# A change to a kernel

A Trainium2 kernel in Tile. Each change is traced through the code before it is run; then its result is given, and at the end why.

## The inputs

From the reference program:

~~~python
D_MODEL = 1024
BATCH = 1
SEQ = 512
DEPTH = 1
GRID_W = 64
HEAD_DIM = 64
NA_HEADS = 8
NA_KH_MAX = 8
NA_KW = 16
NA_QBLK = 16
NA_BAND = 2 * NA_KW
NA_W = NA_HEADS * HEAD_DIM
GQA_HEADS = 8
GQA_KV_HEADS = 2
GQA_QBLK = 128
ROPE_THETA = 10000.0
GQA_Q_W = GQA_HEADS * HEAD_DIM
GQA_KV_W = GQA_KV_HEADS * HEAD_DIM
MEM_TOKENS = 256
MEM_HEADS = 4
MEM_HEAD_DIM = 128
MEM_W = MEM_HEADS * MEM_HEAD_DIM
N_BRANCH = 3
BRANCH_WIDTH = 512
GATE_W = N_BRANCH * D_MODEL
IN_W = 3 * NA_W + GQA_Q_W + 2 * GQA_KV_W + MEM_W + GATE_W
N_EXPERTS = 16
EC_CAPACITY_FACTOR = 2
D_FF_EXPERT = 1024
LN_EPS = 1e-5
RMS_EPS = 1e-6
DN_ALPHA = (2 * DEPTH) ** 0.25
DN_BETA = (8 * DEPTH) ** -0.25
NEG_INF = -1e30
kernel_name = "hybrid_natten_gqa_mem_ec_moe_deepnorm"
_drawn_inputs = setup_inputs
def setup_inputs(seed: int = 0) -> dict:
    key = jax.random.key(seed)
    ks = jax.random.split(key, 20)
    def nrm(k, shape, scale):
        return jax.random.normal(k, shape, jnp.float32) * scale
    return {
        "x": nrm(ks[0], (BATCH, SEQ, D_MODEL), 1.0),
        "mem": nrm(ks[1], (BATCH, MEM_TOKENS, D_MODEL), 1.0),
        "w_in": nrm(ks[2], (DEPTH, D_MODEL, IN_W), D_MODEL ** -0.5),
        "b_gate": nrm(ks[3], (DEPTH, GATE_W), 0.1),
        "na_rpb": nrm(ks[4], (DEPTH, NA_HEADS, 2 * NA_KH_MAX - 1, 2 * NA_KW - 1), 0.05),
        "gqa_q_gain": 1.0 + nrm(ks[5], (DEPTH, HEAD_DIM), 0.1),
        "gqa_k_gain": 1.0 + nrm(ks[6], (DEPTH, HEAD_DIM), 0.1),
        "w_mem_kv": nrm(ks[7], (DEPTH, D_MODEL, 2 * MEM_W), D_MODEL ** -0.5),
        "w_branch": nrm(ks[8], (DEPTH, N_BRANCH, BRANCH_WIDTH, D_MODEL), BRANCH_WIDTH ** -0.5),
        "w_out": nrm(ks[9], (DEPTH, D_MODEL, D_MODEL), D_MODEL ** -0.5 * DN_BETA),
        "ln1_g": 1.0 + nrm(ks[10], (DEPTH, D_MODEL), 0.1),
        "ln1_b": nrm(ks[11], (DEPTH, D_MODEL), 0.02),
        "w_router": nrm(ks[12], (DEPTH, D_MODEL, N_EXPERTS), D_MODEL ** -0.5),
        "w_gate_up": nrm(ks[13], (DEPTH, N_EXPERTS, D_MODEL, 2 * D_FF_EXPERT), D_MODEL ** -0.5),
        "w_down": nrm(ks[14], (DEPTH, N_EXPERTS, D_FF_EXPERT, D_MODEL), D_FF_EXPERT ** -0.5 * DN_BETA),
        "ln2_g": 1.0 + nrm(ks[15], (DEPTH, D_MODEL), 0.1),
        "ln2_b": nrm(ks[16], (DEPTH, D_MODEL), 0.02),
    }
def setup_inputs(seed=0):
    import zlib
    import numpy as np
    out = dict(_drawn_inputs(seed))
    spreads = {}
    factors = {'b_gate': 8.0,
     'na_rpb': 26.693,
     'gqa_q_gain': 8.0,
     'gqa_k_gain': 8.0,
     'ln1_b': 2.799,
     'ln2_b': 2.869}
    for name, (base, spread) in spreads.items():
        noise = np.random.default_rng([zlib.crc32(name.encode()), seed]).standard_normal(out[name].shape)
        drawn = base * np.exp(spread * noise) if base else spread * noise
        out[name] = __import__('jax').numpy.asarray(drawn.astype(out[name].dtype))
    for name, factor in factors.items():
        out[name] = (out[name] * factor).astype(out[name].dtype)
    return out
~~~

## The kernel

This version passes the check below. Parts that the changes do not touch are left out, as marked.

~~~python
import math
from contextlib import ExitStack
import concourse.bass as bass
import concourse.tile as tile
from concourse import mybir
from concourse.masks import make_identity
from concourse._compat import with_exitstack
F32 = mybir.dt.float32
F32R = mybir.dt.float32r
F16 = mybir.dt.float16
I32 = mybir.dt.int32
AF = mybir.ActivationFunctionType
# ... lines 13 to 15 left out
P = 128
D = 1024
S = 512
KD = 8
# ... lines 20 to 28 left out
RING = (("Q2", 2), ("Q1", 2), ("Q5", 2), ("Q7", 2), ("Q4", 2), ("Q3", 2), ("Q6", 2), ("raw", 1), ("Q9", 2), ("VS", 1),
        ("G1", 2), ("M", 2))
# ... lines 31 to 37 left out
def _blocks():
    order = []
    for e in range(NEXP):
# ... lines 41 to 43 left out
        order += [("gu", e, k) for k in range(lead(e), KD)]
    order += [("dn", NEXP - 1, k) for k in range(4)]
    blocks, i, r = [], 0, 0
    while i < len(order):
# ... lines 48 to 56 left out
        if r == 0:
            blocks.insert([t for t, _, _ in blocks].index("raw") + 1, ("X", 0, order[i:i + 1]))
# ... lines 59 to 62 left out
def layer_kernel(ctx: ExitStack, tc: tile.TileContext, xt, xn, first0, wu, bgate, rpb, gains, wrt,
# ... lines 64 to 74 left out
    def R(tag, shape, name, dt=F32, bufs=None):
        return rp.tile(shape, dt, name=name, tag=tag, bufs=bufs)
# ... lines 77 to 81 left out
    def hi_lo(hi, lo, src, ref=None):
        nc.scalar.copy(hi, src)
        hi = hi if ref is None else ref
        nc.vector.tensor_tensor(lo, src, hi.bitcast(F32), op=ALU.subtract)
    def rsqrt(y, v, hv, a):
        nc.vector.tensor_scalar(y.bitcast(I32), v.bitcast(I32), -0.5, RSQRT_SEED, op0=ALU.mult, op1=ALU.add)
        nc.vector.tensor_scalar(hv, v, -0.5, None, op0=ALU.mult)
        for _ in range(3):
            nc.vector.tensor_tensor(a, y, y, op=ALU.mult)
            nc.vector.tensor_tensor(a, a, hv, op=ALU.mult)
            nc.vector.scalar_tensor_tensor(y, a, 1.5, y, op0=ALU.add, op1=ALU.mult)
    def rsqrt_col(var, scale):
        v, hv, y, a = (small([P, 1], n) for n in ("rq_v", "rq_h", "rq_y", "rq_a"))
        nc.gpsimd.tensor_scalar(v, var, scale, LN_EPS, op0=ALU.mult, op1=ALU.add)
        nc.gpsimd.tensor_scalar(hv, v, -0.5, None, op0=ALU.mult)
        nc.gpsimd.tensor_scalar(y.bitcast(I32), v.bitcast(I32), -0.5, RSQRT_SEED, op0=ALU.mult, op1=ALU.add)
        for _ in range(3):
            nc.gpsimd.tensor_scalar(a, y, hv, y, op0=ALU.mult, op1=ALU.mult)
            nc.gpsimd.tensor_scalar(y, a, 1.5, y, op0=ALU.add, op1=ALU.mult)
        return y
    twins = {}
    att = []
    def twin(tag):
        if tag not in twins:
            if tag == "raw":
                t = R("raw", [P, 2, 1024], "raw_twin")
            else:
                if not att:
                    att.append(R("Q7", [P, 4, 1024], "att_twin"))
                t = att[0][:, 0:2] if tag == "P" else att[0][:, 2:4]
            twins[tag] = [t, 0]
        t = twins[tag]
        t[1] += 1
        return t[0][:, (t[1] - 1) % 2]
    los = R("Q9", [P, 4, 1024], "los", F32R)
    NV = 30
    wide_v = []
    def home(i):
        if NV + 2 <= i < NV + 4:
            if not wide_v:
                wide_v.append(R("Q3", [P, 4, 1024], "whl_v", F32R))
            j = 2 * (i - NV - 2)
            return wide_v[0][:, j], wide_v[0][:, j + 1]
        i = (i - 2 * (i >= NV + 4) - NV) % 3
        return los[:, 3] if i == 2 else R("hi", [P, 1024], f"whi{i}", F32R, bufs=2), los[:, i]
    class Stream:
        AHEAD_DMA = 2
        def __init__(self):
            self.nd = 0
            self.ns = 0
            self.used = 0
            self.raw = {}
            self.hl = {}
        def _dma(self):
            i = self.nd
            if 2 <= i < 10:
                if i in (2, 6):
                    self.wide = R("Q4" if i == 2 else "Q5", [P, 4, 1024], f"raw{i}")
                t = self.wide[:, (i - 2) % 4]
            else:
                t = twin("raw")
            nc.sync.dma_start(t, wu[i])
            self.raw[i] = t
            self.nd += 1
            for f in after.pop(i, ()):
                f()
        def _split(self):
            i = self.ns
            if i >= self.nd:
                self._dma()
            raw = self.raw.pop(i)
            if i == N_UNITS - 1:
                both = R("VS", [P, 2, 1024], "wlast", F32R)
                hi, lo = both[:, 0], both[:, 1]
            else:
                hi, lo = home(i)
            hi_lo(hi, lo, raw)
            self.hl[i] = (hi, lo)
            self.ns += 1
        def prefetch(self, n=2):
            while self.ns < min(N_UNITS, self.used + n):
                self._split()
            while self.nd < min(N_UNITS, self.ns + self.AHEAD_DMA):
                self._dma()
        def take(self, n=1):
            while self.ns < self.used + n:
                self._split()
            r = [self.hl.pop(self.used + j) for j in range(n)]
            self.used += n
# ... lines 171 to 186 stand in the diff
    xl = R("G1", [P, KD, S], "xl", F32R)
# ... lines 188 to 211 stand in the diff
    nc.sync.dma_start(csn_t, csn)
    gain_t = consts[:, 256:384].rearrange("p (a d) -> p a d", a=2)
    nc.sync.dma_start(gain_t, bass.AP(tensor=gains.tensor, offset=gains.offset, ap=[[0, P], [64, 2], [1, 64]]))
    nc.gpsimd.tensor_scalar(gain_t[:, 0], gain_t[:, 0], 0.125, None, op0=ALU.mult)
    mask_t = consts[:, 384:480].rearrange("p (a d) -> p a d", a=3)
    nc.sync.dma_start(mask_t, nmask)
    bg_t = consts[:, 480:504]
    nc.sync.dma_start(bg_t, bgate)
    nc.gpsimd.tensor_scalar(bg_t, bg_t, 0.5, None, op0=ALU.mult)
    iota_t = cp.tile([P, CAP], F32, name="iota_t")
    nc.sync.dma_start(iota_t, iota)
    wr_t = cp.tile([P, KD, NEXP], F32, name="wr_t")
    nc.sync.dma_start(wr_t, wrt)
    lnT = cp.tile([P, 5, KD], F32, name="lnT")
    nc.sync.dma_start(lnT[:, :2], lnt)
    gb_s, gb_c, gb_t = (cp.tile([15, n], F32, name="gb_" + k)[:, :1] for k, n in (("s", 1), ("c", 1), ("t", 33)))
    pairs = cp.tile([P, 2, 64], F32, name="pairs")
    gsel = cp.tile([15, 4], F32R, name="gsel")
    nc.vector.tensor_reduce(gb_s, ident[:15, 9:15], axis=AX.X, op=ALU.add)
    nc.vector.tensor_scalar(gb_c, gb_s, -2.0, 1.0, op0=ALU.mult, op1=ALU.add)
    for i, (a, b) in enumerate(((7, 13), (8, 14), (0, 9))):
        nc.vector.tensor_tensor(gsel[:, i:i + 1], ident[:15, a:a + 1], ident[:15, b:b + 1], op=ALU.add)
    nc.vector.tensor_tensor(gb_t, ident[:15, 3:4], ident[:15, 11:12], op=ALU.add)
    nc.vector.tensor_tensor(gsel[:, 2:3], gsel[:, 2:3].bitcast(F32), gb_t, op=ALU.add)
    nc.vector.tensor_tensor(gb_t, ident[:15, 1:2], ident[:15, 10:11], op=ALU.add)
    for i in (4, 12):
        nc.vector.tensor_tensor(gsel[:, 3:4] if i == 12 else gb_t, gb_t, ident[:15, i:i + 1], op=ALU.add)
    gT = cp.tile([P, KD], F32, name="gT")
    nc.gpsimd.tensor_scalar(gT, lnT[:, 0], 1.0 / X_SCALE, None, op0=ALU.mult)
    def t_piece(acc, whi, wlo, rh, rl, nk):
        for k in range(nk):
            w_h, w_l = whi(k), wlo(k)
            nc.tensor.matmul(acc, w_h, rh[:, k], start=(k == 0), stop=False)
            nc.tensor.matmul(acc, w_h, rl[:, k], start=False, stop=False)
            nc.tensor.matmul(acc, w_l, rh[:, k], start=False, stop=(k == nk - 1))
    def t_unit(acc, u, rh, rl, low_last=False):
        h = u[0].rearrange("p (k c) -> p k c", k=KD)
        lo = u[1].rearrange("p (k c) -> p k c", k=KD)
        if low_last:
            for k in range(KD):
                nc.tensor.matmul(acc, h[:, k], rh[:, k], start=(k == 0), stop=False)
                nc.tensor.matmul(acc, h[:, k], rl[:, k], start=False, stop=False)
            for k in range(KD):
                nc.tensor.matmul(acc, lo[:, k], rh[:, k], start=False, stop=(k == KD - 1))
            return
        t_piece(acc, lambda k: h[:, k], lambda k: lo[:, k], rh, rl, KD)
    def n_chunk(acc, us, ah, al, m, hooks={}):
        c = slice(m * P, (m + 1) * P)
        for k in range(KD):
            hooks.get(k, lambda: None)()
            h = us[k // 4][0].rearrange("p (k c) -> p k c", k=4)[:, k % 4]
            lo = us[k // 4][1].rearrange("p (k c) -> p k c", k=4)[:, k % 4]
            nc.tensor.matmul(acc, ah[:, k, c], h, start=(k == 0), stop=False)
            nc.tensor.matmul(acc, ah[:, k, c], lo, start=False, stop=False)
            nc.tensor.matmul(acc, al[:, k, c], h, start=False, stop=(k == KD - 1))
    def wide_part(acc, u, kp, ah, al, m):
        c = slice(m * P, (m + 1) * P)
        h, lo = (x.rearrange("p (k c) -> p k c", k=2) for x in u)
        for k in range(2):
            kk = 2 * kp + k
# ... lines 272 to 290 stand in the diff
        ST["A5"] = zz[:, 0:2]
        ST["A6"] = zz[:, 2:4]
        mk = ST["A5"][:, 0].rearrange("p (h t) -> p h t", h=4)
        mv = ST["A6"][:, 0].rearrange("p (m f) -> p m f", m=2)
        qm = R("Q2", [P, 4, S], "qmT")
        ST.update(mkT=mk, mv=mv, qmT=qm)
        def k_item(h):
# ... lines 298 to 309 stand in the diff
            u, = ws.take()
            ws.prefetch()
            acc = PB("mm", f"qm{h}")
            t_unit(acc, u, xh, xl)
            yield
# ... lines 315 to 333 stand in the diff
    def rope_stages(q, zs, nh, which):
        n = NT * nh
        z = zs.rearrange("p m (h f) -> p (m h) f", f=64)
        sqf, t = ST["rope"]
        sq = sqf[:, :n * 64].rearrange("p (g f) -> p g f", f=64)
        t = t[:, :n * 64]
        zr = ST["zr"][:, q % 2, :n * 64]
        ss = small([P, n], f"ss{n}", bufs=1)
        rs = small([P, n], f"rs{n}", bufs=1)
        def s1():
            nc.scalar.activation(sq, z, AF.Square)
        def s2():
            nc.vector.tensor_reduce(ss, sq, axis=AX.X, op=ALU.add)
            nc.vector.tensor_scalar(ss, ss, 1.0 / 64.0, RMS_EPS, op0=ALU.mult, op1=ALU.add)
            rsqrt(rs, ss, small([P, n], f"sh{n}", bufs=1), small([P, n], f"sa{n}", bufs=1))
        def s3():
            nc.vector.tensor_tensor(z, z, rs[:, :, None].to_broadcast([P, n, 64]), op=ALU.mult)
            nc.vector.tensor_tensor(z, z, gain_t[:, which, None, :].to_broadcast([P, n, 64]), op=ALU.mult)
        def s4():
            z2 = zs.rearrange("p m (h i two) -> p m h i two", i=32, two=2)
            u2 = sqf[:, :n * 64].rearrange("p (m h i two) -> p m h i two", m=NT, i=32, two=2)
            t2 = t.rearrange("p (m h i two) -> p m h i two", m=NT, i=32, two=2)
            d2 = zr.rearrange("p (m h i two) -> p m h i two", m=NT, i=32, two=2)
            cb = csn_t[:, :, 0, None, :].to_broadcast([P, NT, nh, 32])
            sb = csn_t[:, :, 1, None, :].to_broadcast([P, NT, nh, 32])
            for i in range(2):
                nc.gpsimd.tensor_tensor(t2[:, :, :, :, i], z2[:, :, :, :, i], cb, op=ALU.mult)
                nc.gpsimd.tensor_tensor(u2[:, :, :, :, i], z2[:, :, :, :, 1 - i], sb, op=ALU.mult)
            for i, op in enumerate((ALU.subtract, ALU.add)):
                nc.gpsimd.tensor_tensor(d2[:, :, :, :, i], t2[:, :, :, :, i], u2[:, :, :, :, i], op=op)
        def heads_T(pair):
            tp = PB("mm", f"rT{q}{pair}", (P, NT, P))
            zc = zr.rearrange("p (m c) -> p m c", m=NT)
            for m in range(NT):
                nc.tensor.transpose(tp[:, m], zc[:, m, pair * P:(pair + 1) * P], ident)
            return tp.rearrange("p m c -> p (m c)")
        def sk():
            tp = heads_T(0)
            for g in range(2):
                src = tp[g * 64:g * 64 + 64]
                for o in (0, 64):
                    nc.scalar.copy(khh[o:o + 64, g], src)
                for o in (0, 64):
                    nc.vector.tensor_tensor(klo[o:o + 64, g], src, khh[o:o + 64, g].bitcast(F32), op=ALU.subtract)
        def sq_(pair):
            hp = 2 * (q - 1) + pair
            tp = heads_T(pair)
            for h in range(2):
                src = tp[h * 64:h * 64 + 64]
                d = ST["qs"][hp // 2][:, 2 * (hp % 2) + h]
                hb = 64 * (hp // 2)
                lb = 64 - hb
                nc.scalar.copy(d[hb:hb + 64], src)
                nc.vector.tensor_tensor(d[lb:lb + 64], src, d[hb:hb + 64].bitcast(F32), op=ALU.subtract)
        khh, klo = ST["khh"], ST["klo"]
        if which:
            return [s1, s2, s3, s4, sk]
        return [s1, s2, s3, s4, lambda: sq_(0), lambda: sq_(1)]
    def g_gqa():
        kk = R("Q6", [P, 4, S], "kk", F32R)
        qs = R("Q4", [P, 8, S], "qs", F32R)
        ST["b01"] = b01 = R("Q5", [P, 4, 1024], "ropevg")
        b1t = b01[:, 2:4]
        vg = b1t[:, 0, :512].rearrange("p (m f) -> p m f", m=NT)
        ST.update(khh=kk[:, 0:2], klo=kk[:, 2:4], vg=vg, qs=(qs[:, 0:4], qs[:, 4:8]),
                  rope=(vs_t[:, 0], b1t[:, 1]), zr=b01[:, 0:2])
        rope = []
        for q in range(3):
            us = ws.take(2)
            zs = ST["A5" if q % 2 else "A6"][:, 1, :512 if q == 0 else 1024].rearrange("p (m c) -> p m c", m=NT)
            for m in range(NT):
                acc = PB("mm", f"gq{q}{m}")
                n_chunk(acc[:, :256], us, xh, xl, m)
                ws.prefetch(2 if m == NT - 1 else 1)
                yield
                if q == 0:
                    nc.scalar.copy(zs[:, m], acc[:, :P])
                    nc.scalar.copy(vg[:, m], acc[:, P:256])
                else:
                    nc.scalar.copy(zs[:, m], acc[:, :256])
# ... lines 414 to 417 left out
    def g_na_v():
        v = ST["b01"][:, 0:2].rearrange("p a (b f) -> p (a b) f", f=S)
        ST["v_na"] = v
        us = ws.take(4)
        ws.prefetch(0)
        for m in range(NT):
            acc = PB("mm", f"nv{m}")
            for kp in range(4):
                wide_part(acc, us[kp], kp, xh, xl, m)
                if kp == 1 and m:
                    ws.prefetch((0, 1, 1, 2)[m])
                if kp % 2:
                    yield
# ... lines 431 to 435 left out
    def gate_piece(g, j, dst):
        u, = ws.take()
        ws.prefetch()
        acc = PB("mm", f"gate{g}{j}")
        t_unit(acc, u, xh, xl)
        return lambda: nc.scalar.activation(dst, acc, AF.Tanh, bias=bg_t[:, g * 8 + j:g * 8 + j + 1], scale=0.5)
    def proj_piece(u, jj, yh, yl, nm):
        acc = PB("mm", nm)
        h = u[0].rearrange("p (k c) -> p k c", k=4)[:, :, jj * P:(jj + 1) * P]
        lo = u[1].rearrange("p (k c) -> p k c", k=4)[:, :, jj * P:(jj + 1) * P]
        t_piece(acc, lambda k: h[:, k], lambda k: lo[:, k], yh, yl, 4)
        return acc
    def g_branch(g, first, pre=None):
        if first:
            ST["macc"] = R("M", [P, KD, S], "macc")
        macc = ST["macc"]
        for jp in range(4):
            th = []
            for jj in range(2):
# ... lines 455 to 457 left out
                yield
                ev()
            u, = ws.take()
            ws.prefetch()
            for jj in range(2):
                j = 2 * jp + jj
                acc = proj_piece(u, jj, *ST[f"y{g}"], f"pr{g}{j}")
                yield
                if first:
# ... lines 467 to 471 left out
            if pre:
                yield from pre(jp)
    def g_na_qk(hp):
# ... lines 475 to 478 left out
        for i in range(2):
            u, = ws.take()
            ws.prefetch()
            acc = PB("mm", f"nqk{hp}{i}")
            t_unit(acc, u, xh, xl)
            yield
# ... lines 485 to 499 left out
    def g_na_gates():
        sg = R("Q4", [P, KD, S], "sg")
        ST["sg"] = sg
        for j in range(8):
            ev = gate_piece(0, j, sg[:, j])
            yield
# ... lines 506 to 511 left out
    class MemUnit:
# ... lines 513 to 529 left out
        def T(self):
            self.t = PB("T", f"mt{self.hp}{self.m}", (P, 4, P))
            for i in range(4):
                nc.tensor.transpose(self.t[:, i], self.p[:, i // 2, (i % 2) * P:(i % 2 + 1) * P], ident)
# ... lines 534 to 543 left out
        def yev(self):
            yh, yl = ST["y2"]
            d = (slice(None), slice(2 * self.hp, 2 * self.hp + 2), slice(self.m * P, (self.m + 1) * P))
            hi_lo(yh[d], yl[d], self.y)
    class GqaUnit:
# ... lines 549 to 570 left out
        def T(self):
            self.t = []
            for h in range(2):
                t = PB("T", f"gt{self.hp}{self.m}{h}", (P, 4, P))
                for kc in range(4):
                    nc.tensor.transpose(t[:, kc], self.p[:, h, kc * P:(kc + 1) * P], ident)
# ... lines 577 to 588 left out
        def yev(self):
            yh, yl = ST["y1"]
            d = (slice(None), self.hp, slice(self.m * P, (self.m + 1) * P))
            hi_lo(yh[d], yl[d], self.y[:, :P])
# ... lines 593 to 612 left out
    class NaUnit:
# ... lines 614 to 617 left out
        def S(self):
            self.s = [PB("S", f"ns{self.id}{h}", (P, 2, 256)) for h in range(2)]
# ... lines 620 to 644 left out
        def T(self):
            self.t = [PB("T", f"nt{self.id}{h}", (P, 4, P)) for h in range(2)]
            for h in range(2):
                for i in range(2):
                    for kc in range(2):
                        nc.tensor.transpose(self.t[h][:, 2 * i + kc], self.p[:, h, i, kc * P:(kc + 1) * P], ident)
# ... lines 651 to 667 left out
        def yev(self):
            yh, yl = ST["y0"]
            d = (slice(None), self.hp, slice(2 * self.cp2 * P, 2 * (self.cp2 + 1) * P))
            hi_lo(yh[d].rearrange("p (i c) -> p i c", i=2), yl[d].rearrange("p (i c) -> p i c", i=2), self.y[:, :, :P])
    class Attn:
        def __init__(self):
            self.units = []
            self.pipe = [None, None]
        def add(self, us):
            self.units += us
        def step(self):
            u = self.units.pop(0) if self.units else None
            a, b = self.pipe
            if u is None and a is None and b is None:
# ... lines 682 to 702 left out
    def run(gen, every=0.0, delay=0):
        acc = -every * delay
        for _ in gen:
# ... lines 706 to 776 left out
    yg = R("Q2", [P, 8, S], "yg", F32R)
# ... lines 778 to 790 left out
    def between(jp):
        while at.units:
            at.step()
        if jp < 3:
            na_bias(jp + 1)
            yield from g_na_qk(jp + 1)
# ... lines 797 to 809 left out
    def router_scale():
        for i, w in ((1, wb_t), (0, wg_t)):
            nc.vector.tensor_tensor(w, wr_t, lnT[:, i, :, None].to_broadcast([P, KD, NEXP]), op=ALU.mult)
# ... lines 813 to 816 left out
    def router_centre():
        nc.vector.tensor_copy(rb, wps[0][:, NEXP:])
        nc.vector.scalar_tensor_tensor(wg_t, wps[0][:, None, :NEXP].to_broadcast([P, KD, NEXP]), -1.0 / D, wg_t,
# ... lines 820 to 836 left out
    mh = R("G0", [P, KD, S], "mh", F32R)
    ml = R("G1", [P, KD, S], "ml", F32R)
    macc = ST["macc"]
    def g_na_proj():
        late = []
        for jp in range(4):
            u, = ws.take()
            for jj in range(2):
                j = 2 * jp + jj
                acc = proj_piece(u, jj, *ST["y0"], f"pr0{j}")
                yield
# ... lines 848 to 850 left out
                if jj == 0:
                    if late:
                        lo_part(*late.pop(0))
                    ws.prefetch()
# ... lines 855 to 883 left out
    def r_transpose(m, k0, n=4):
# ... lines 885 to 887 left out
        for j in range(n):
            k = k0 + j
            nc.tensor.transpose(tp[:, j], x1(m)[:, k * P:(k + 1) * P], ident)
            XT[m, k] = t[:, j]
        nc.scalar.copy(t, tp)
    def r_logits(m, k0, n=4):
# ... lines 894 to 896 left out
        if k0 == 4:
            nc.tensor.matmul(lg, ident, lgA[:, m], start=True, stop=False)
# ... lines 899 to 932 left out
    def affinity(ms):
# ... lines 934 to 941 left out
        yield
# ... lines 943 to 945 left out
        yield
    def r_back(m):
        ap = PB("Y", f"ap{m}")
        nc.tensor.transpose(ap[:NEXP, :P], aff[:, m], ident)
# ... lines 950 to 966 left out
    def wo_part(acc, m, u, kp, c, n, last):
        h, lo = (x.rearrange("p (k c) -> p k c", k=2) for x in u)
        tok = slice(m * P, (m + 1) * P)
        for k in range(2):
            kk = 2 * kp + k
            nc.tensor.matmul(acc, mh[:, kk, tok], h[:, k, c:c + n], start=(kk == 0), stop=False)
            nc.tensor.matmul(acc, mh[:, kk, tok], lo[:, k, c:c + n], start=False, stop=False)
            nc.tensor.matmul(acc, ml[:, kk, tok], h[:, k, c:c + n], start=False, stop=(kk == KD - 1))
    accs = [PB(("mm", "mm", "mm", "Y")[m], f"wo{m}") for m in range(NT)]
    for kp in range(4):
        u, = ws.take()
        ws.prefetch(2)
        for m in range(NT):
            wo_part(accs[m], m, u, kp, 0, 512, kp == 3)
            if kp == 3:
                wo_evac(m, accs[m], 0, 512, 0)
# ... lines 983 to 986 left out
    us = ws.take(2)
    ws.prefetch(2)
    us += ws.take(2)
    ring.upto(9)
    def w_rest(m, c, n, q, hooks={}):
        acc = PB("S", f"woc{m}{c}")
        for kp in range(4):
            hooks.get(kp, lambda: None)()
            wo_part(acc[:, :n], m, us[kp], kp, c, n, kp == 3)
        wo_evac(m, acc, 512 + c, n, q)
    def rounds(src, lead, dst, back):
        for r in range(8):
# ... lines 999 to 1002 left out
            yield
            if r < 7:
                nc.vector.match_replace(out=win, in_to_replace=t, in_values=win, imm_value=-1.0)
                yield
# ... lines 1007 to 1009 left out
    def all_of(g):
        for _ in g:
# ... lines 1012 to 1014 left out
    def keep_warm(n):
        warm2 = PB("T", "warm2")
        for _ in range(n):
            nc.tensor.matmul(warm2[:, :P], ident, ident, start=True, stop=True)
# ... lines 1019 to 1027 left out
    def sort_first():
        for _ in range(8):
# ... lines 1030 to 1066 left out
    nc.tensor.matmul(thp[:, :NEXP], cut.to_broadcast([NEXP, P]), ident[:NEXP, :NEXP], start=True, stop=True)
# ... lines 1068 to 1075 left out
    for k in range(NT):
        for lo, hi, t in ((0, k, 1), (k + 1, NT, 0)):
            if lo < hi:
                nc.tensor.matmul(cnp[:, lo:hi], tri_t[t], msk[:, k:k + 1].to_broadcast([P, hi - lo, 2, NEXP]),
# ... lines 1080 to 1088 left out
    nc.scalar.copy(id16, ident)
# ... lines 1090 to 1105 left out
    def gather(qd, e0=0, n=4):
# ... lines 1107 to 1112 left out
        for f in range(KD):
# ... lines 1114 to 1124 left out
            yield
# ... lines 1126 to 1145 left out
    def gate_up(e, ks):
        qd, i = divmod(e, 4)
        if ks[0] == 0:
            GU[e] = (PB("S", f"g{e}"), PB("T", f"u{e}"))
        for k in ks:
            w = ring.get("gu", e, k)
            xs = XS[qd][k // 4][:, k % 4, i * CAP:(i + 1) * CAP]
            for b in range(2):
                for hf in range(2):
                    nc.tensor.matmul(GU[e][b][hf * 64:hf * 64 + 64], xs,
                                     w[b][hf] if isinstance(w[b], list) else w[b][:, hf * 512:hf * 512 + 512],
                                     start=(k == 0), stop=(k == KD - 1))
# ... lines 1158 to 1166 left out
    def h_transpose(e):
        h = HT[e]
        if e == NEXP - 1:
            t = HT[e] = homes[0]
            for i, copy in enumerate((nc.scalar.copy, nc.vector.tensor_copy)):
                tp = PB("mm", f"ht{e}{i}", (P, 2, P))
                for c in range(2):
                    nc.tensor.transpose(tp[:, c], h[:, (2 * i + c) * P:(2 * i + c + 1) * P], ident)
# ... lines 1175 to 1177 left out
        for c in range(4):
            nc.tensor.transpose(tp[:, c], h[:, c * P:(c + 1) * P], ident)
# ... lines 1180 to 1183 left out
    def down(e):
# ... lines 1185 to 1197 left out
        if e > 11:
# ... lines 1199 to 1201 left out
            for o in range(2):
                c = slice(o * 512, (o + 1) * 512)
                hi_lo(t[:64, c], t[64:, c], y[o * 64:o * 64 + 64], t[:64, c])
# ... lines 1205 to 1213 left out
        for o in range(2):
            c = slice(o * 512, (o + 1) * 512)
            hi_lo(yh[r, c], yl[r, c], y[o * 64:o * 64 + 64])
# ... lines 1217 to 1243 left out
    def norm_rows():
# ... lines 1245 to 1249 left out
        yield
# ... lines 1251 to 1256 left out
        yield
# ... lines 1258 to 1313 left out
    def own_tables():
        nc.gpsimd.tensor_tensor(pairs[:, 0], ident[:, :64], ident[:, 64:], op=ALU.add)
# ... lines 1316 to 1381 left out
    def own_norm(e, y, t):
# ... lines 1383 to 1389 left out
        yield
# ... lines 1391 to 1448 left out
    for e in range(NEXP):
        if e == 0:
            for ks in ((0, 1), (2, 3, 4), (5, 6, 7)):
                gate_up(0, ks)
                steps(g0, g0, g0)
            all_of(g0)
        elif e < NEXP - 1:
# ... lines 1456 to 1478 left out
            for k in range(lead(e), KD):
# ... lines 1480 to 1492 left out
                elif e == 13 and k == 4:
                    own_links()
                elif e == 13 and k in (5, 7):
                    combine_one(12, k - 5)
                    combine_one(12, k - 4)
                elif e == 14 and k in (3, 5):
                    combine_one(13, k - 3)
                    combine_one(13, k - 2)
                    all_stats(k - 3)
                    all_stats(k - 2)
        else:
            gate_up(e, (0,))
            own_rows(14, range(NT))
            h_transpose(e - 1)
            for m in range(NT):
                all_norm(m)
            gate_up(e, (1,))
            for m in range(NT - 1):
                all_affine(m)
            down(e - 1)
            n14 = own_norm(14, own14[0][:, 0], own14[0][:, 0])
            steps(n14)
            all_affine(3)
            for k in range(2, KD):
                gate_up(e, (k,))
                if k == 3:
                    all_of(n14)
                elif k > 3:
                    own_rows(15, (k - 4,))
        act_h(e)
        if e in (3, 7):
            all_of(gather(e // 4 + 1))
    h_transpose(NEXP - 1)
    down(NEXP - 1)
    all_of(own_norm(15, own[0], own14[0][:, 1]))
    own_out()
def _perm(a):
    return a.reshape(8, 8, 8, -1).swapaxes(0, 1).reshape(512, -1)
def _down_slots(w):
    import numpy as np
    a = w.reshape(NEXP, 4, 2, 128, 1024).swapaxes(2, 3).reshape(NEXP, 4, 128, 2048).copy()
    return a
def _expert_rows(wgu, wdn):
    import numpy as np
    dn = _down_slots(wdn)
    unit = {"gu": lambda e, k: wgu[e, k * P:(k + 1) * P], "dn": lambda e, k: dn[e, k]}
    return np.concatenate([np.stack([unit[t](e, k) for t, e, k in keys], 1).reshape(-1, 2048) for _, _, keys in _blocks()])
def _norm_rows(g1, b1, g2, b2):
    import numpy as np
    r = np.zeros((15, 1024), np.float32)
    for i in (0, 2, 9):
        r[i, 512:] = g2[512:]
    for i in (1, 10):
        r[i, 512:] = b2[512:]
    for i in (3, 5, 11):
        r[i, :512] = g2[:512]
    for i in (4, 6, 12):
        r[i, :512] = b2[:512]
    for i in (7, 13):
        r[i] = g1
    for i in (8, 14):
        r[i] = b1
    return r
def _prep(inp):
    import numpy as np
    f = np.float32
    x = np.asarray(inp["x"])[0]
    xp = _perm(x)
    w_in = np.asarray(inp["w_in"])[0]
    w_mem = np.asarray(inp["w_mem_kv"])[0]
    w_br = np.asarray(inp["w_branch"])[0]
    w_out = np.asarray(inp["w_out"])[0]
    def tu(w, c):
        return w[:, c:c + 128].reshape(8, 128, 128).swapaxes(0, 1).reshape(128, 1024)
    def nu(w, c, h):
        return w[h * 512:(h + 1) * 512, c:c + 256].reshape(4, 128, 256).swapaxes(0, 1).reshape(128, 1024)
    def wide(w, c, kp):
        return w[kp * 256:(kp + 1) * 256, c:c + 512].reshape(2, 128, 512).swapaxes(0, 1).reshape(128, 1024)
    def pu(g, jp):
        return w_br[g][:, jp * 256:(jp + 1) * 256].reshape(4, 128, 256).swapaxes(0, 1).reshape(128, 1024)
# ... lines 1573 to 1579 stand in the diff
    units += [wide(w_in, 1024, kp) for kp in range(4)]
    qk = lambda hp: [tu(w_in, hp * 128), tu(w_in, 512 + hp * 128)]
    units += qk(0)
    for jp in range(4):
        units += [gate(1, 2 * jp), gate(1, 2 * jp + 1), pu(1, jp)]
        if jp < 3:
            units += qk(jp + 1)
    units += [gate(0, j) for j in range(8)]
    units += [pu(0, jp) for jp in range(4)]
    units += [wide(w_out, o * 512, kp) for o in range(2) for kp in range(4)]
    assert len(units) == N_UNITS
    t = np.arange(512)
    b, r, c = t // 64, (t // 8) % 8, t % 8
    orig = r * 64 + b * 8 + c
    inv = (f(10000.0) ** (-np.arange(0, 32, 2, dtype=f) / f(32))).astype(f)
    ang = np.concatenate([r.astype(f)[:, None] * inv, (b * 8 + c).astype(f)[:, None] * inv], -1).astype(f)
    csn = np.stack([np.cos(ang), np.sin(ang)], 1).astype(f)
    csn = csn.reshape(4, 128, 2, 32).swapaxes(0, 1)
    p = np.arange(128)
    s = 8 * (p // 64) + p % 8
    nmask = np.zeros((128, 3, 32), f)
    for ty in range(3):
        v = -8 * ty + np.arange(32)[None, :]
        lo = s - 8
        lo = np.maximum(lo, 0) if ty == 0 else (np.minimum(lo, 0) if ty == 2 else lo)
        ok = (v >= lo[:, None]) & (v < lo[:, None] + 16)
        nmask[:, ty] = np.where(ok, 0.0, NEG)
    before = (orig[:, None] <= orig[None, :]).astype(np.float16)
    tri = np.stack([before[:128, 128:256], before[128:256, :128], before[:128, :128]])
    rpbp = np.zeros((8, 15, 63), f)
    rpbp[:, :, 16:47] = np.asarray(inp["na_rpb"])[0]
    rpbr = np.stack([rpbp[:, 7 - rr:15 - rr] for rr in range(8)])
    memt = np.asarray(inp["mem"])[0].T.reshape(8, 128, 256).swapaxes(0, 1)
# ... lines 1613 to 1619 stand in the diff
        "gains": np.stack([np.asarray(inp["gqa_q_gain"])[0], np.asarray(inp["gqa_k_gain"])[0]]),
        "wrt": np.asarray(inp["w_router"])[0].reshape(8, 128, 16).swapaxes(0, 1),
        "lnp": _norm_rows(*(np.asarray(inp[n])[0] for n in ("ln1_g", "ln1_b", "ln2_g", "ln2_b"))),
        "lnt": np.stack([np.asarray(inp[n])[0].reshape(8, 128).T for n in ("ln1_g", "ln1_b")], 1),
        "wx": _expert_rows(np.asarray(inp["w_gate_up"])[0], np.asarray(inp["w_down"])[0]),
        "csn": csn, "nmask": nmask, "tri": tri,
        "iota": np.broadcast_to(np.arange(1, 65, dtype=f), (128, 64)),
    }
_ORDER = ("xt", "xn", "first0", "wu", "bgate", "rpb", "gains", "wrt", "lnp", "lnt", "wx", "csn", "nmask", "tri", "iota")
def kernel(**inputs):
    import numpy as np
    import concourse.bacc as bacc
    from concourse.bass_utils import run_bass_kernel_spmd
    nc = bacc.Bacc("TRN2", target_bir_lowering=False, num_devices=1, dynamic_dma_scratch_size=1024)
    prep = _prep(inputs)
    arrays, args = {}, []
    for name in _ORDER:
        a = np.ascontiguousarray(prep[name])
        arrays[f"in_{name}"] = a
        args.append(nc.dram_tensor(f"in_{name}", a.shape, mybir.dt.from_np(a.dtype), kind="ExternalInput").ap())
    args.append(nc.dram_tensor("out_0", (128, 4, 1024), F32, kind="ExternalOutput").ap())
    with tile.TileContext(nc) as tc:
        layer_kernel(tc, *args)
    r = run_bass_kernel_spmd(nc, [arrays], core_ids=[0])
    o = r.results[0]["out_0"].swapaxes(0, 1).reshape(8, 8, 8, 1024).swapaxes(0, 1)
    return np.ascontiguousarray(o.reshape(1, 512, 1024))
~~~

## The check

Each version is built for the chip and then run in the instruction-level simulator with its race detector on. The run must end, and the outputs must be finite and agree with the reference within bounds. A version can fail by a data race, a semaphore race, a deadlock, NaN or inf, wrong values, a read of memory that it has not written, or a refusal by the build. The simulator fills memory that was never written with NaN and refuses most reads of bytes that still belong to an earlier tile. Tile gives a tile its slot at its first write; tiles of one tag take their slots in the order in which the code first writes them, while other ready work may be reordered; a deadlock over slots is found when the kernel is built.

## Change 1, to the kernel above

~~~diff
--- before.py
+++ after.py
@@ -171,16 +171,21 @@
             return r
     after = {}
     ws = Stream()
-    fr = R("Q2", [P, 4, 768], "first")
-    fh = R("M", [P, 4, 768], "firsth", F32R)
-    fl = R("Q6", [P, 4, 768], "firstl", F32R)
-    def first_part(t, k, o, n):
-        return t[:, k // 2, o + (k % 2) * n:o + (k % 2) * n + n]
+    fr = R("Q2", [P, 4096], "first")
+    fh = R("M", [P, 4096], "firsth", F32R)
+    fl = R("Q6", [P, 4096], "firstl", F32R)
+    def mem_at(t, k):
+        c = 768 * k if k < 4 else 2048 + 256 * k
+        return t[:, c:c + 256]
+    def first_w(t, k):
+        return t[:, 768 * k + 256:768 * k + 768]
+    def first_split(a, b):
+        hi_lo(fh[:, a:b], fl[:, a:b], fr[:, a:b])
     class Mem:
         def __init__(self, t):
             self.t = t
         def __getitem__(self, ix):
-            r = first_part(self.t, ix[1], 0, 256)
+            r = mem_at(self.t, ix[1])
             return r[:, ix[2]] if len(ix) > 2 else r
     memh, meml = Mem(fh), Mem(fl)
     xh = R("G0", [P, KD, S], "xh", F32R)
@@ -188,24 +193,22 @@
     xr = R("Q1", [P, KD, S], "xr")
     def load_x(c):
         nc.sync.dma_start(xr[:, 2 * c:2 * c + 2], xt[:, 2 * c:2 * c + 2])
-    for i in range(4):
-        nc.sync.dma_start(fr[:, i], first0[:, i])
-    ws.nd = 1
-    for _ in range(5):
+    for a, b in ((0, 768), (768, 1536), (1536, 2304), (2304, 3072), (3072, 4096)):
+        nc.sync.dma_start(fr[:, a:b], first0[:, a:b])
+    ws.nd = 2
+    for _ in range(4):
         ws._dma()
     for c in range(4):
         load_x(c)
         ws._dma()
-    for i in range(4):
-        hi_lo(fh[:, i], fl[:, i], fr[:, i])
-    ws.hl[0] = None
-    ws.ns = 1
+    ws.hl[0] = ws.hl[1] = None
+    ws.ns = 2
     def split_x(c):
         hi_lo(xh[:, 2 * c:2 * c + 2], xl[:, 2 * c:2 * c + 2], xr[:, 2 * c:2 * c + 2])
     ident = cp.tile([P, P], F32, name="ident")
     make_identity(nc, ident)
     warm = PB("Y", "warm")
-    for _ in range(9):
+    for _ in range(7):
         nc.tensor.matmul(warm[:, :P], ident, ident, start=True, stop=True)
     consts = R("oh", [P, 504], "consts")
     csn_t = consts[:, :256].rearrange("p (m a i) -> p m a i", m=NT, a=2)
@@ -272,19 +275,21 @@
             nc.tensor.matmul(acc, ah[:, kk, c], h[:, k], start=(kk == 0), stop=False)
             nc.tensor.matmul(acc, ah[:, kk, c], lo[:, k], start=False, stop=False)
             nc.tensor.matmul(acc, al[:, kk, c], h[:, k], start=False, stop=(kk == KD - 1))
-    def spin(n):
-        for _ in range(n):
-            nc.tensor.matmul(warm[:, :P], ident, ident, start=True, stop=True)
-    def first_unit(acc):
-        for i in range(4):
-            ks = (2 * i, 2 * i + 1)
-            spin(1)
-            for k in ks:
-                nc.tensor.matmul(acc, first_part(fh, k, 512, P), memh[:, k], start=(k == 0), stop=False)
-            spin(2)
-            for k in ks:
-                nc.tensor.matmul(acc, first_part(fh, k, 512, P), meml[:, k], start=False, stop=False)
-                nc.tensor.matmul(acc, first_part(fl, k, 512, P), memh[:, k], start=False, stop=(k == KD - 1))
+    def first_rows(accs):
+        for k in range(2):
+            for m in range(2):
+                nc.tensor.matmul(accs[m], mem_at(fr, k)[:, m * P:m * P + P], first_w(fr, k), start=(k == 0), stop=False)
+        for k in range(2, 4):
+            for a, b in ((fh, fh), (fl, fh), (fh, fl)):
+                for m in range(2):
+                    nc.tensor.matmul(accs[m], mem_at(a, k)[:, m * P:m * P + P], first_w(b, k), start=False, stop=False)
+    def late_rows(accs, u, kp):
+        h, lo = (x.rearrange("p (k c) -> p k c", k=2) for x in u)
+        for a, b in ((memh, h), (meml, h), (memh, lo)):
+            for k in range(2):
+                for m in range(2):
+                    nc.tensor.matmul(accs[m], a[:, 2 * kp + k, m * P:m * P + P], b[:, k], start=False,
+                                     stop=(kp == 3 and k == 1 and b is lo))
     ST = {}
     def g_mem():
         zz = R("Q3", [P, 4, 1024], "mkvzs")
@@ -298,12 +303,8 @@
             u, = ws.take()
             ws.prefetch()
             acc = PB("mm", f"mk{h}")
-            if h == 0:
-                first_unit(acc[:, :256])
-            else:
-                t_unit(acc[:, :256], u, memh, meml, h == 1)
-            if h >= 2:
-                split_x(h - 2)
+            t_unit(acc[:, :256], u, memh, meml)
+            split_x(h)
             yield
             nc.vector.tensor_copy(mk[:, h], acc[:, :256])
         def q_item(h):
@@ -315,19 +316,24 @@
             nc.scalar.activation(qm[:, h], acc, AF.Copy, scale=1.0 / math.sqrt(128.0))
         def v_items():
             accs = [PB("mm", f"mv{m}") for m in range(2)]
-            for kp in range(4):
+            ws.take(2)
+            first_rows(accs)
+            for a, b in ((1536, 2304), (2304, 3072), (3072, 4096)):
+                first_split(a, b)
+            yield
+            for kp in range(2, 4):
+                ws.prefetch(1)
+                if kp == 3:
+                    hi_lo(*(t[:, :1536].rearrange("p (k c) -> p k c", k=2)[:, :, :256] for t in (fh, fl, fr)))
+                    ws.prefetch(2)
                 u, = ws.take()
-                ws.prefetch()
-                for m in range(2):
-                    wide_part(accs[m], u, kp, memh, meml, m)
-                if kp < 2:
-                    split_x(2 + kp)
+                late_rows(accs, u, kp)
                 yield
             for m in range(2):
                 nc.scalar.copy(mv[:, m], accs[m])
+        yield from v_items()
         for h in range(4):
             yield from k_item(h)
-        yield from v_items()
         for h in range(4):
             yield from q_item(h)
     bg = []
@@ -1573,7 +1579,7 @@
     gate = lambda g, j: tu(w_in, 2816 + g * 1024 + j * 128)
     mk = lambda h: [tu(w_mem, h * 128)]
     qm = lambda h: [tu(w_in, 2304 + h * 128)]
-    units = mk(0) + mk(1) + mk(2) + mk(3) + [wide(w_mem, 512, kp) for kp in range(4)] + qm(0) + qm(1) + qm(2) + qm(3)
+    units = [wide(w_mem, 512, kp) for kp in range(4)] + mk(0) + mk(1) + mk(2) + mk(3) + qm(0) + qm(1) + qm(2) + qm(3)
     units += [nu(w_in, 1536 + q * 256, h) for q in (2, 0, 1) for h in range(2)]
     for jp in range(4):
         units += [gate(2, 2 * jp), gate(2, 2 * jp + 1), pu(2, jp)]
@@ -1613,7 +1619,8 @@
     return {
         "xt": xp.T.reshape(8, 128, 512).swapaxes(0, 1),
         "xn": xp.reshape(4, 128, 1024).swapaxes(0, 1),
-        "first0": np.concatenate([memt.reshape(128, 4, 512), units[0].reshape(128, 4, 256)], -1),
+        "first0": np.concatenate([np.concatenate([memt[:, :4], np.concatenate(units[:2], 1).reshape(128, 4, 512)], -1).reshape(128, 3072),
+                                  memt[:, 4:].reshape(128, 1024)], 1),
         "wu": np.stack(units),
         "bgate": np.asarray(inp["b_gate"])[0].reshape(24, 128).T,
         "rpb": rpbr,
~~~

### Trace

1. The hunks, in order.
 - Hunk 1: `fr`, `fh`, `fl` (tags Q2, M, Q6) go from `[P, 4, 768]` to `[P, 4096]`. `mem_at`, `first_w` and `first_split` replace `first_part`, and `Mem` now uses `mem_at`.
 - Hunk 2: five DMAs fill `fr`, `ws.nd = 2` with four plus four `_dma` calls, and `ws.ns = 2` with two `None` entries. The four up-front `hi_lo(fh[:, i], fl[:, i], fr[:, i])` calls are deleted. Warm matmuls go from 9 to 7.
 - Hunk 3: `spin` and `first_unit` go, while `first_rows` and `late_rows` arrive (two PSUM accumulators of tag mm).
 - Hunk 4: `k_item` always uses `t_unit` and calls `split_x(h)`.
 - Hunk 5: `v_items` is rewritten and runs before the k items.
 - Hunk 6: the unit order becomes four wide memory units, then four mk, then qm.
 - Hunk 7: `first0` becomes `[128, 4096]`.

2. Host layout against device indices. `np.concatenate(units[:2], 1)` is `[128, 2048]`, reshaped to `(128, 4, 512)`. `wide` places two 512-column row blocks per unit, so index k is the row block k*128. Joined to `memt[:, :4]`, row k is 256 memory columns, then 512 weight columns. `mem_at` for k=0 gives 0:256 and for k=3 gives 2304:2560. `first_w` for k=3 gives 2560:3072. For k=4, `2048 + 256 * k` is 3072; for k=7 it is 3840, ending at 4096. The layouts agree and nothing runs out of bounds.

3. Space. `fr` and `fh` are 4096*4 = 16384 bytes. Q2 also holds `yg` `[P, 8, S]`, 16384 bytes, and M holds `macc` of the same size. For Q6, `kk` is `[P, 4, S]`, 8192 bytes, and the old `fl` was 12288. `RING` gives Q6 two units, and a unit of `_expert_rows` is 2048 fp32 columns, so the ring tile is 2*8192 = 16384 bytes. The new `fl` therefore does not exceed the tag's existing size, as far as the printed parts show.

4. Stream counters. After `ws.nd = 2`, four `_dma` calls take i=2..5. i=2 creates the Q4 wide tile, and `(i - 2) % 4` gives 0..3. The next four take i=6..9 in the Q5 tile. Units 0 and 1 come only from `first0`. The old code fetched unit 1 into the raw twin; that use disappears and the twin simply starts its count at unit 10. `ws.take(2)` sees ns=2 and used=0, so it pops two `None` values without a split, and used=2.

5. Middle and last trips of `v_items`. At kp=2, `prefetch(1)` splits unit 2 into home(2): (2-30)%3=2, so `los[:, 3]`, `los[:, 2]`. At kp=3, `prefetch(1)` splits unit 3 (index 0), and `prefetch(2)` with used=3 splits unit 4 (index 1). `take` returns unit 3. In k_item(0), take returns unit 4 and prefetch splits 5 and 6. Unit 5 reuses unit 2's home, whose readers in `late_rows` were already written in the code, so the reuse has its dependency.

6. First trip of the group: which bytes does `first_rows` read? For k=0,1 it reads `mem_at(fr, k)` and `first_w(fr, k)`, columns 0:1536 of `fr`. The DMAs `(0, 768), (768, 1536)` wrote those. Both operands are F32, so the pair matches in dtype. `start=(k == 0)` opens each accumulator once, and the two accumulators are separate tiles. This part closes.

7. For k=2 the pairs are `(fh, fh), (fl, fh), (fh, fl)`. The first matmul reads `fh[:, 1536:1792]` (its first 128 columns for m=0) as the stationary operand and `fh[:, 1792:2304]` as the moving one. Who writes them? Candidate one is the old up-front loop `hi_lo(fh[:, i], fl[:, i], fr[:, i])`, which the diff deletes. Candidate two is `first_split`, a name that the diff introduces, so any call of it must be in an added line. The only calls are in `v_items`:
 `first_rows(accs)`
 `for a, b in ((1536, 2304), (2304, 3072), (3072, 4096)): first_split(a, b)`
 The reads are traced before the writes.

8. Could an earlier item write `fh` first? `g_mem` runs `yield from v_items()` before any `k_item`. The third writer, `hi_lo(*(t[:, :1536]...` at kp == 3, comes later still and covers only columns 0:256 and 768:1024. The `_dma` calls write raw tiles, and `split_x` writes `xh` and `xl`. No line before `first_rows` writes `fh` or `fl`.

9. Could scheduling rescue it? Tile derives its edges from the order in which accesses are traced. A read followed by a write of the same bytes becomes a write-after-read edge, so the splits at 1536:2304 and 2304:3072 are held behind the matmuls instead of feeding them. Moreover, `fh` and `fl` have had no write at all when they are read, so neither tile has been given a slot. The matmuls for k=2 and k=3 thus touch memory that was never written under those names. If bytes were fetched at all, they would be the NaN fill.

10. Remaining readers. `late_rows` for kp=2,3 reads memory blocks 4..7, columns 3072:4096, written by the third `first_split` beforehand. Its last matmul has `b is lo`, k=1 and kp=3, so `stop` falls on the group's end. `k_item` needs `memh` blocks 0..7: 0 and 1 come from the kp == 3 `hi_lo`, 2 and 3 from `first_split`. `split_x(h)` for h=0..3 covers all eight k blocks of `xh` and `xl` before the first `q_item`. These close.

11. Weighing. Layout, unit order, stream counters, homes and accumulation flags hold together. The fault is the order of `first_rows(accs)` and the `first_split` loop: sixteen of the matmul operand reads per accumulator pair and more precede their only producer. It is met on every schedule, in the first item of `g_mem`, before any value reaches an output, so NaN or wrong values would only be later symptoms. A correction to the count: k=2,3 times three pairs times two m gives twelve matmuls, all with both operands unwritten. The forecast is a failure by reading memory never written.

Verdict before the run: it reads memory that it has not written, or goes out of bounds (chance of passing: 3 in 100).

### Result

The version read memory that it had not written, or went out of bounds.

~~~text
RuntimeError: Attempt to read data for sbuf tensor firsth_71 (id: 8) accessed memory that's uninitialized
~~~

## Trying a fix

Step 7 already found it: `firsth_71` (id 8) in the message is `fh`, read by `first_rows(accs)` for k=2 before any `first_split` call. The splits must precede those reads in the code; the k=0,1 pairs, which read only `fr`, need not wait for them.

~~~diff
--- before.py
+++ after.py
@@ -318,7 +318,7 @@
             accs = [PB("mm", f"mv{m}") for m in range(2)]
             ws.take(2)
-            first_rows(accs)
             for a, b in ((1536, 2304), (2304, 3072), (3072, 4096)):
                 first_split(a, b)
+            first_rows(accs)
             yield
             for kp in range(2, 4):
~~~

Columns 1536:3072 of `fh` and `fl` are now written before `first_rows` reads them, and 3072:4096 before `late_rows`. The splits need only the `fr` loads, so no cycle arises. No tile, count or bank is added. What remains is a fault hidden so far: the fuller Q2, M and Q6 tiles, the shifted raw twin, or left-out code that counts the yields of `g_mem`. The printed parts give no sign of one. Chance of passing: 85 in 100.

The patched version passed the check.

The run confirms that the splits for k=2 and 3 must come first in the code; the patched version was not run on a chip. The patch cures the fault and gives up no part of the change: the k=0,1 matmuls read only `fr` and share no write with the splits, so no overlap is lost by data. The run tested the remaining hunks together, and none alone.

## Why change 1 failed

Tile orders accesses to the same bytes as the code traces them, so a write issued after a read can only wait for that read and never feed it. Before the change, the up-front `hi_lo` loop over `fh`, `fl` and `fr` stood ahead of every reader.

A chip would be harmed too: the matmuls would accumulate whatever bytes SBUF held into `mv`. That is not run; it follows from the code's order.

The trace in hindsight. The forecast of the failure was right. Steps 7 and 8 decided it. Step 11 first says "sixteen of the matmul operand reads per accumulator pair and more"; two k, three pairs and two m give 12 matmuls with 24 operand reads in all, 12 per accumulator, and the step itself restores the 12. Step 3 rests on a guess about the ring tile's size, since those lines are left out. Step 9's remark that neither tile had a slot is not confirmed: the message names an sbuf tensor and calls its data uninitialized. The patched version's pass settles, for the build and the simulator only, the doubts over space, layout and stream counters in steps 2 to 5.

To carry over. When a change moves or divides the writes of a tile, list for each range of it the first read in traced order and check that a write of that range is issued before it.
